# A change to a kernel

A Trainium2 kernel in raw Bass. Each change is traced through the code before it is run; then its result is given, and at the end why.

## The inputs

From the reference program:

~~~python
D_MODEL = 1024
BATCH = 1
SEQ = 512
DEPTH = 1
DEC_BATCH = 1
DEC_SEQ = 32
PAST_LEN = 128
CHUNK = 64
N_HEADS = D_MODEL // 128
HEAD_DIM = 64
V_DIM = 2 * HEAD_DIM
QK_WIDTH = N_HEADS * 2 * HEAD_DIM
V_WIDTH = N_HEADS * V_DIM
ROT_DIM = HEAD_DIM // 4
ROPE_THETA = 500000.0
ATTN_SCALE = HEAD_DIM ** -0.5
Q_BLOCK = 128
POOL_WINDOWS = (2, 4, 8, 16)
N_POOL_GROUPS = 4
POOL_WIDTH = D_MODEL // 2
POOL_GROUP_DIM = POOL_WIDTH // N_POOL_GROUPS
POOL_BUF = max(POOL_WINDOWS) - 1
N_EXPERT_GROUPS = 4
EXPERTS_PER_GROUP = 4
N_EXPERTS = N_EXPERT_GROUPS * EXPERTS_PER_GROUP
EXPERT_TOP_K = 2
EXPERT_HIDDEN = D_MODEL // 2
IN_WIDTH = POOL_WIDTH + 2 * QK_WIDTH + V_WIDTH + 2 * D_MODEL
IN_SPLITS = (POOL_WIDTH, POOL_WIDTH + QK_WIDTH, POOL_WIDTH + 2 * QK_WIDTH, POOL_WIDTH + 2 * QK_WIDTH + V_WIDTH)
RMS_EPS = 1e-6
kernel_name = 'hybrid_pool_diffattn_hiermoe_stream_step'
~~~

The reference program's inputs, by name, type and shape:

~~~text
x_prompt: float32 [1, 512, 1024]
x_sample: float32 [1, 32, 1024]
cache_k: float32 [1, 1, 128, 8, 128]
cache_v: float32 [1, 1, 128, 8, 128]
state_pool: float32 [1, 1, 15, 512]
norm_mix_g: float32 [1, 1024]
w_in: float32 [1, 1024, 5632]
b_gate: float32 [1, 2048]
lambda_q1: float32 [1, 64]
lambda_k1: float32 [1, 64]
lambda_q2: float32 [1, 64]
lambda_k2: float32 [1, 64]
subln_g: float32 [1, 128]
pool_w: float32 [1, 4, 128, 128]
pool_scale: float32 [1, 512]
w_pool_branch: float32 [1, 512, 1024]
w_attn_branch: float32 [1, 1024, 1024]
w_out: float32 [1, 1024, 1024]
norm_ffn_g: float32 [1, 1024]
w_router_group: float32 [1, 1024, 4]
b_router_group: float32 [1, 4]
w_router_expert: float32 [1, 4, 1024, 4]
b_router_expert: float32 [1, 4, 4]
w_expert_gate: float32 [1, 16, 1024, 512]
w_expert_up: float32 [1, 16, 1024, 512]
w_expert_down: float32 [1, 16, 512, 1024]
final_norm_g: float32 [1024]
~~~

## The kernel

This version passes the check below. Parts that the changes do not touch are left out, as marked.

~~~python
import math
from contextlib import ExitStack
import concourse.bass as bass
import numpy as np
from concourse import mybir
F32 = mybir.dt.float32
F32R = mybir.dt.float32r
I32 = mybir.dt.int32
ALU = mybir.AluOpType
ACT = mybir.ActivationFunctionType
AX = mybir.AxisListType
P = 128
D = 1024
KD = D // P
SEQ, DEC, PAST = 512, 32, 128
TOK = SEQ + DEC
HALF = TOK // 2
NT = 5
LAST = P - DEC
HEADS, HD, CHUNK = 8, 64, 64
POOLW, NG, GD, BUF = 512, 4, 128, 15
WINDOWS = (2, 4, 8, 16)
EPS = 1e-6
SCALE = HD ** -0.5
LAM_INIT = 0.8 - 0.6 * math.exp(-0.3 * 0)
ROT, THETA = 16, 500000.0
EXPERTS, EG, EPG, HID = 16, 4, 4, 512
Q0, GATE0 = POOLW, POOLW + 3 * D
NEG = -1e30
CLAMP, BIG_SCALE, BIG_SUM = 1.5e18, 2.0 ** -70, 2.0 ** 116
TILES_PER_EXPERT = -(-TOK // P)
ROWS = TILES_PER_EXPERT * EXPERTS
NO_ROW = 2048
UW = BUF + SEQ + BUF + DEC
US = BUF + SEQ + BUF
SLOT = 1024
RA, S, RM = 4, 4, 24
C_ID, C_COS, C_SIN, C_INV, C_TRI, C_ONE = 0, 128, 288, 448, 508, 636
C_IOTA, C_VAL, C_LIST, C_STEP, C_TILE, C_NONE, C_SLOT, C_W = (
# ... lines 40 to 47 left out
    for col, f in ((C_COS, np.cos), (C_SIN, np.sin)):
# ... lines 49 to 67 left out
def build(nc, a, o):
    base0 = nc.sbuf_base
    base0 = (base0 + 63) // 64 * 64
    K = 1024
    ends = [0]
    def at(name, off, shape, dt=F32):
        n = int(np.prod(shape[1:])) * 4
        ends[0] = max(ends[0], off + n)
        return nc.alloc_sbuf_tensor_at(name, shape, dt, offset=base0 + off)
    def region(off):
        pos = [off]
        def take(name, shape, dt=F32):
            t = at(name, pos[0], shape, dt)
            pos[0] += (int(np.prod(shape[1:])) * 4 + 31) // 32 * 32
            return t
        take.pos = pos
        return take
    with ExitStack() as ctx:
        sem = lambda n: ctx.enter_context(nc.semaphore(n))
        wh = at("wh", 0, [P, S, SLOT], F32R)
        wl = at("wl", 16 * K, [P, S, SLOT], F32R)
# ... lines 89 to 115 left out
        HR = 58 * K + 64
        assert small.pos[0] <= HR, small.pos[0]
        hr = region(HR)
        qkv = hr("qkv", [P, NT, 384])
        E = [hr("E0", [P, 2, 384]), hr("E1", [P, 2, 512])]
        qh = hr("qh", [P, TOK], F32R)
        ql = hr("ql", [P, TOK], F32R)
        kh = hr("kh", [P, SEQ], F32R)
        kl = hr("kl", [P, SEQ], F32R)
        kth = hr("kth", [P, 2 * P], F32R)
        ktl = hr("ktl", [P, 2 * P], F32R)
        vh = hr("vh", [P, NT + 1, P], F32R)
        vl = hr("vl", [P, NT + 1, P], F32R)
        ath = hr("ath", [P, 4, P], F32R)
        atl = hr("atl", [P, 4, P], F32R)
        assert hr.pos[0] <= 99 * K, hr.pos[0]
        r0 = region(HR)
        sq = r0("sq", [P, 2, D])
        xn = r0("xn", [P, 2, D])
        r1 = region(HR)
        dd = r1("dd", [P, NG, TOK])
        ddh = r1("ddh", [P, NG, TOK], F32R)
        ddl = r1("ddl", [P, NG, TOK], F32R)
        B1 = r1("B1", [P, NG, UW])
        r2 = region(HR)
        mh = r2("mh", [P, KD, TOK], F32R)
# ... lines 142 to 161 left out
        hTh = at("hTh", 119 * K, [P, KD, TOK], F32R)
        hTl = at("hTl", 136 * K, [P, KD, TOK], F32R)
        mA = at("mA", 153 * K, [P, KD, TOK])
        U = at("U", 153 * K, [P, NG, UW])
# ... lines 166 to 199 left out
        ps = ctx.enter_context(nc.psum_tensor("ps", [P, 8, 512], F32))
        h2d = nc.dram_tensor("h2_rows", [TOK, D], F32, kind="Internal").ap()
        yd = nc.dram_tensor("expert_rows", [2 * TOK, D], F32, kind="Internal").ap()
# ... lines 203 to 213 left out
        acc_mm, acc_ev, rope_done, vhi_done, vlo_done, ckv_in, kv_out = (sem(n) for n in (
            "acc_mm", "acc_ev", "rope_done", "vhi_done", "vlo_done", "ckv_in", "kv_out"))
        tr_mm, tr_hi, tr_lo, sc_mm, nb_done, exp_done, am_done, ta_mm, ath_done, atl_done, av_mm, av_ev = (
            sem(n) for n in ("tr_mm", "tr_hi", "tr_lo", "sc_mm", "nb_done", "exp_done", "am_done", "ta_mm",
                             "ath_done", "atl_done", "av_mm", "av_ev"))
        an_done, at_mm, at_hi, at_lo = sem("an_done"), sem("at_mm"), sem("at_hi"), sem("at_lo")
        ab_sum, ab_hi, ab_lo, o_mm, o_ev = (sem(n) for n in (
            "ab_sum", "ab_hi", "ab_lo", "o_mm", "o_ev"))
        gb_in, h2_done, h2_mm, h2_ev, lg_mm, gd_done, ge_done, sel_done, pos_mm, hot_done, ls_mm, id_done, xg_clear = (
            sem(n) for n in ("gain_in", "h2_done", "h2_mm", "h2_ev", "lg_mm", "gd_done", "ge_done",
                             "sel_done", "pos_mm", "hot_done", "list_mm", "id_done", "xg_clear"))
        eps_done, warm_chain = sem("eps_done"), sem("warm_chain")
        cum_done, gb_mm, gb_ev, gate_done = sem("cum_done"), sem("gate_mm"), sem("gate_ev"), sem("gate_done")
        sp_go = sem("sp_go")
        m_raw = [sem(f"m_raw{i}") for i in range(RM)]
        m_hi, m_lo, m_mm, p_ch, p_go, xg_mm, xg_hi, xg_lo = (sem(n) for n in (
            "m_hi", "m_lo", "m_mm", "pool_chain", "pool_go", "xg_mm", "xg_hi", "xg_lo"))
        si_done, hid_done, hid_mm, hid_hi, hid_lo, y_ev = (sem(n) for n in (
            "silu_done", "hid_done", "hid_mm", "hid_hi", "hid_lo", "y_ev"))
        g_in = [sem(f"gather_in{i}") for i in range(2)]
        y_out = [sem(f"y_out{i}") for i in range(2)]
# ... lines 235 to 239 left out
        col = lambda t: slice(P * t, P * t + P) if t < 4 else slice(TOK - P, TOK)
        w_in = a["w_in"][0]
        def columns(w, c0, rows0, rows=4):
            return w[rows0 * P:(rows0 + rows) * P, c0:c0 + 256].rearrange("(k p) n -> p k n", p=P)
        ws, jobs = [], []
        def job(stage, i, views):
            jobs.append((stage, i, list(range(len(ws), len(ws) + len(views)))))
            ws.extend(views)
# ... lines 248 to 261 left out
        NCH = O0 + 8
        LAST_ROWS, MAP = (next(j for j, (s, i, _) in enumerate(jobs) if (s, i) == v) for v in (("last", 0), ("pl", 1)))
# ... lines 264 to 266 left out
        WH = 768
        FINAL = (0, 4, 1, 2, 3)
        HALVES = (slice(0, HD), slice(HD, P))
        GATE_BLOCKS = {0: (2,), 2: (3,), 3: (4,), 4: (5,)}
        def words(n):
            if n < H0:
                return 512 if n == jobs[MAP][2][0] else SLOT
            return WH if n < GB0 else SLOT
        def later_source(n):
            if n < AB0:
                m, q = divmod(n - GB0, 2)
                return columns(w_in, GATE0 + D + 256 * m, 4 * q)
            if n < O0:
                m, q = divmod(n - AB0, 2)
                return columns(a["w_attn_branch"][0], 256 * m, 4 * q)
            m, q = divmod(n - O0, 4)
            return a["w_out"][0][2 * P * q:2 * P * (q + 1), 512 * m:512 * (m + 1)].rearrange("(k p) n -> p k n", p=P)
        def head_source(h, k):
            return w_in[P * k:P * (k + 1), Q0:Q0 + 3 * D].rearrange(
                "p (s h c) -> p s h c", s=3, h=HEADS)[:, :, h, :]
        def arrival(n):
            return raw_in[n % RA], 16 * sum(1 for m in range(n + 1) if m % RA == n % RA and not H0 <= m < GB0)
        def raw_view(n, src):
            d = rawA[:, n % RA, 0:words(n)]
            return d.rearrange("p (k n) -> p k n", k=src.shape[1])
# ... lines 292 to 294 left out
        def split_slot(n):
            if n < O0 + S:
                return wh[:, n % S, :], wl[:, n % S, :]
            i, j = divmod(n - O0 - S, 2)
            return woh[i][:, j, :], wol[i][:, j, :]
# ... lines 300 to 306 left out
            def load(n, src):
                if n >= RA:
                    sp.wait_ge(lo_done, n - RA + 1)
                sp.dma_start(raw_view(n, src), src).then_inc(raw_in[n % RA], 16)
# ... lines 311 to 334 left out
            def load_head(n, h, q):
                sp.wait_ge(lo_done, n - RA + 1)
                sp.sem_inc(sp_go, 1)
                for k in range(2):
                    d = rawA[:, (H0 + q) % RA, 384 * k:384 * k + 384].rearrange("p (s c) -> p s c", s=3)
                    sp.dma_start(d, head_source(h, 2 * q + k)).then_inc(raw_h[(H0 + q) % RA], 16)
# ... lines 341 to 361 left out
            def head_out(g):
                sp.wait_ge(rope_done, g + 1)
                sp.sem_inc(sp_go, 1)
                for j, (dp, ds) in enumerate(((new_k, new_ks), (new_v, new_vs))):
                    c = slice(P * (j + 1), P * (j + 2))
                    sp.dma_start(dp[:, g, :].rearrange("(t p) c -> p t c", p=P), qkv[:, 0:4, c]).then_inc(kv_out, 16)
                    sp.dma_start(ds[:, g, :], qkv[LAST:P, 4, c]).then_inc(kv_out, 16)
# ... lines 369 to 380 left out
            def moe_load(slot, e, c):
                d = rawM[:, slot, :]
                if c < 8:
                    half, q = divmod(c, 4)
                    d = d.rearrange("p (k m n) -> p k m n", k=2, m=2)
                    for m in range(2):
                        src = moe_src[m][e, 2 * P * q:2 * P * (q + 1), 256 * half:256 * (half + 1)]
                        sp.dma_start(d[:, :, m, :], src.rearrange("(k p) n -> p k n", p=P)).then_inc(m_raw[slot], 16)
                else:
                    sp.dma_start(d, moe_src[2][e, P * (c - 8):P * (c - 7), :]).then_inc(m_raw[slot], 16)
# ... lines 391 to 407 left out
            def next_load(slot, e, c, n):
                sp.wait_ge(m_lo, n - RM + 1)
                sp.sem_inc(sp_go, 1)
                moe_load(slot, e, c)
# ... lines 412 to 441 left out
            def y_out_rows(t):
                dst, r = (o["y_prompt"][0, t * P:(t + 1) * P], slice(0, P)) if t < 4 else (o["y_sample"][0], slice(LAST, P))
                sp.dma_start(dst, ob[r, t, :]).then_inc(f_out, 16)
# ... lines 445 to 458 left out
        def _(pool):
            def gather(i, par, copies):
                pool.tensor_copy(idn[:, par:par + 1], idi[:, bass.ds(i, 1)]).then_inc(p_ch, 1)
                pool.wait_ge(p_ch, copies)
                pool.sem_inc(p_go, 1)
                pool.indirect_dma_start(xg[:, par, :], None, h2d[:, :],
                                        bass.IndirectOffsetOnAxis(ap=idn[:, par:par + 1], axis=0),
                                        bounds_check=TOK - 1, oob_is_err=False).then_inc(g_in[par], 16)
            def scatter(i, par):
                pool.wait_ge(y_ev, 2 * i + 3)
                pool.sem_inc(p_go, 1)
                pool.tensor_copy(ydn[:, par:par + 1], ydi[:, bass.ds(i, 1)]).then_inc(p_ch, 1)
                pool.wait_ge(p_ch, 2 * i + 4)
                pool.sem_inc(p_go, 1)
                pool.indirect_dma_start(yd[:, :], bass.IndirectOffsetOnAxis(ap=ydn[:, par:par + 1], axis=0),
                                        yb[:, par, :], None, bounds_check=2 * TOK - 1, oob_is_err=False).then_inc(y_out[par], 16)
            for t in range(NT):
                pool.wait_ge(h2_done, t + 1)
                if t < 4:
                    pool.dma_start(h2d[t * P:(t + 1) * P], hb[:, t % 2, :]).then_inc(y_out[t % 2], 16)
                else:
                    pool.dma_start(h2d[SEQ:TOK], hb[LAST:P, t % 2, :]).then_inc(y_out[t % 2], 16)
            pool.wait_ge(o_mm, NT)
            pool.memset(xg[:], 0.0).then_inc(xg_clear, 1)
# ... lines 483 to 488 left out
            def pair(ip):
                for par in range(2):
                    i = 2 * ip + par
                    pool.wait_ge(xg_mm, i + 1)
                    pool.sem_inc(p_go, 1)
                    gather(i + 2, par, 2 * i + 3)
                    scatter(i, par)
# ... lines 496 to 506 left out
        def _(act):
            def hi(n, w=None):
                if H0 <= n < GB0:
                    act.wait_ge(raw_h[n % RA], 32 * ((n - H0) // 4 + 1))
# ... lines 511 to 518 left out
                w = words(n)
                nc.scalar.activation(split_slot(n)[0][:, 0:w], rawA[:, n % RA, 0:w], ACT.Copy).then_inc(hi_done, 1)
            split = [0]
            def split_to(n):
                while split[0] <= n:
                    hi(split[0])
                    split[0] += 1
            def root(rows, t, scratch, done):
                roots[0] += 1
                nc.scalar.activation(scratch, x[rows, t, :], ACT.Square, accum_out=rsx[rows, t:t + 1]).then_inc(ach, 1)
                act.wait_ge(ach, roots[0])
                nc.scalar.activation(rsx[rows, t:t + 1], rsx[rows, t:t + 1], ACT.Sqrt, scale=1.0 / D,
                                     bias=eps[rows]).then_inc(done, 1)
            roots, every, warms = [0], slice(0, P), [0]
            def warm(function):
                warms[0] += 1
                if warms[0] > 1:
                    act.wait_ge(warm_chain, warms[0] - 1)
                nc.scalar.activation(warmed[:], eps[:], function).then_inc(warm_chain, 1)
            act.wait_ge(eps_done, 1)
            warm(ACT.Sqrt)
            for t in range(NT):
                act.wait_ge(x_in[t], 16 if t < 4 else 32)
                root(every, t, sq[:, t % 2, :], rt_done)
            for t in range(NT):
                act.wait_ge(xt_mm, t + 1)
                b, n0, c0 = 2 * (t % 4), P if t < 4 else DEC, P * t
                v = ps[:, b:b + 2, :].rearrange("p b (k n) -> p b k n", k=4)[:, :, :, P - n0:P]
                nc.scalar.activation(hTh[:, :, c0:c0 + n0].rearrange("p (b k) n -> p b k n", b=2), v,
                                     ACT.Copy).then_inc(xt_hi, 1)
                split_to(t - 1)
            act.wait_ge(st_mm, 1)
            act.wait_ge(pad_done, 1)
            nc.scalar.activation(U[:, :, BUF + SEQ:US], ps[:, 2, :].rearrange("p (g n) -> p g n", g=4)[:, :, 0:BUF],
                                 ACT.Copy).then_inc(st_ev, 1)
            act.wait_ge(lam_s, 1)
            nc.scalar.activation(lame[:], lame[:], ACT.Exp).then_inc(lam_e, 1)
            act.wait_ge(w_small, 14 * 16)
            for j, (stage, i, chunks) in enumerate(jobs):
# ... lines 558 to 567 left out
                if stage == "u":
                    n1 = SEQ - HALF
                    nc.scalar.activation(U[:, 2 * i:2 * i + 2, BUF:BUF + HALF], acc[:, :, 0, :], ACT.Copy)
                    nc.scalar.activation(U[:, 2 * i:2 * i + 2, BUF + HALF:BUF + SEQ], acc[:, :, 1, 0:n1], ACT.Copy)
                    nc.scalar.activation(U[:, 2 * i:2 * i + 2, US:UW], acc[:, :, 1, n1:HALF], ACT.Copy).then_inc(ws_act, 1)
                elif stage == "gA":
                    for c in range(2):
# ... lines 575 to 577 left out
                    if i == 1:
                        act.wait_ge(pool_done, 1)
                        nc.scalar.activation(ddh[:], dd[:], ACT.Copy).then_inc(dh_done, 1)
                elif stage == "last":
                    nc.scalar.activation(pst[96:P, :, :], ps[96:P, b:b + 2, :], ACT.Copy).then_inc(ws_act, 1)
                elif stage == "pl":
                    for c in range(2):
# ... lines 585 to 588 left out
            def hi_head(q, n, rnd, w=WH):
                sl = (H0 + q) % S
                if w == WH:
                    act.wait_ge(raw_h[sl], 32 * (rnd + 1))
                else:
                    act.wait_ge(*arrival(n))
                act.wait_ge(mm_done, n - S + 1)
                nc.scalar.activation(wh[:, sl, 0:w], rawA[:, sl, 0:w], ACT.Copy).then_inc(hi_done, 1)
            def evacuate(h):
                for t in range(NT):
                    if t < 4:
                        act.wait_ge(acc_mm, 4 * h + t + 1)
                    else:
                        act.wait_ge(mm_done, H0 + 4 * h + 4)
                    if t == 0 and not (isinstance(h, int) and h == 0):
                        act.wait_ge(kv_out, 64 * h)
                        act.wait_ge(tr_lo, 2 * h)
                        act.wait_ge(vlo_done, h)
                    nc.scalar.activation(qkv[:, t, :], ps[:, t, 0:384], ACT.Copy).then_inc(acc_ev, 1)
            def step(g, s):
                if s >= 2:
                    act.wait_ge(av_mm, NT * g + s - 1)
                    nc.scalar.activation(bsq[:], ps[:, 7, 0:P], ACT.Square, scale=BIG_SCALE,
                                         accum_out=ssb[:, s - 2, bass.ds(g, 1)])
                    nc.scalar.activation(att[:, s - 2, g, :], ps[:, 7, 0:P], ACT.Copy).then_inc(av_ev, 1)
                if 1 <= s <= NT:
                    kb = s if s < NT else 2
                    act.wait_ge(ta_mm, NT * g + s)
                    nc.scalar.activation(ath[:, 0:kb, :], ps[:, 7, 0:kb * P].rearrange("p (k n) -> p k n", k=kb),
                                         ACT.Copy).then_inc(ath_done, 1)
                if s < NT:
                    n = P * (s + 1) if s < 4 else 2 * P
                    act.wait_ge(nb_done, NT * g + s + 1)
                    if s >= 2:
                        act.wait_ge(ta_mm, NT * g + s - 1)
                    elif not (isinstance(g, int) and g == 0):
                        act.wait_ge(ta_mm, NT * g)
                    for m in range(2):
                        ins = nc.scalar.activation(E[s % 2][:, m, 0:n], ps[:, 5 + m, 0:n], ACT.Exp,
                                                   bias=nb[:, s % 2, m:m + 1], scale=SCALE,
                                                   accum_out=esum[:, s % 2, m:m + 1])
                    ins.then_inc(exp_done, 1)
            def attend(g, nxt, gate_blocks={}):
                act.wait_ge(acc_ev, NT * (g + 1))
                if not (isinstance(g, int) and g == 0):
                    act.wait_ge(av_mm, NT * g)
                act.wait_ge(ckv_in, 32 * (g + 1))
                nc.scalar.activation(vh[:, 0:NT, :], qkv[:, :, 2 * P:3 * P], ACT.Copy)
                nc.scalar.activation(vh[:, NT, :], ckv[:, 1, :], ACT.Copy).then_inc(vhi_done, 1)
                act.wait_ge(tr_mm, 2 * g + 1)
                nc.scalar.activation(qh[:, 0:SEQ], ps[:, 5, :], ACT.Copy)
                nc.scalar.activation(kh[:], ps[:, 6, :], ACT.Copy).then_inc(tr_hi, 1)
                act.wait_ge(tr_mm, 2 * g + 2)
                nc.scalar.activation(qh[:, SEQ:TOK], ps[:, 7, LAST:P], ACT.Copy)
                nc.scalar.activation(kth[:], ps[:, 7, P:3 * P], ACT.Copy).then_inc(tr_hi, 1)
                nxt(3)
                nxt(4)
                for s in range(NT):
                    for b in gate_blocks.get(s, ()):
                        gate_block(b)
                    step(g, s)
                    if s == 2:
                        nxt(5)
                    if s == 4:
                        nxt(6)
            def gate_block(b):
                if b % 2:
                    act.wait_ge(mm_done, GB0 + b + 1)
                else:
                    act.wait_ge(gb_mm, b // 2 + 1)
                nc.scalar.activation(gate[:, b, :].rearrange("p (h n) -> p h n", h=2),
                                     ps[:, 2 * (b % 2):2 * (b % 2) + 2, 0:HALF], ACT.Copy).then_inc(gb_ev, 1)
            split_to(H0 + 6)
            act.wait_ge(out_done, 32)
            evacuate(0)
            def head(h, w_next=WH):
                n = H0 + 4 * h
                if not (isinstance(h, int) and h == 1):
                    step(h - 2, NT)
                    step(h - 2, NT + 1)
                attend(h - 1, lambda k: hi_head(k % 4, n + k, h + k // 4, WH if k == 3 else w_next))
                evacuate(h)
# ... lines 671 to 687 left out
            for t in range(NT):
# ... lines 689 to 691 left out
                nc.scalar.activation(hTh[:, :, c0:c0 + n0].rearrange("p (b k) n -> p b k n", b=2), v,
                                     ACT.Copy, scale=sbg[:, 0:1]).then_inc(at_hi, 1)
            split_to(AB0 + 3)
            for c in range(KD):
                if c == 0:
                    act.wait_ge(gb_ev, KD)
                nc.scalar.activation(gate[:, c, :], gate[:, c, :], ACT.Sigmoid, bias=bg[:, KD + c:KD + c + 1]).then_inc(gate_done, 1)
            for m in range(4):
                split_to(AB0 + 2 * m + 4)
                act.wait_ge(ab_sum, m + 1)
                nc.scalar.activation(mh[:, 2 * m:2 * m + 2, :], mA[:, 2 * m:2 * m + 2, :], ACT.Copy).then_inc(ab_hi, 1)
            split_to(NCH - 1)
            for t in range(NT):
# ... lines 705 to 711 left out
                nc.scalar.activation(h2T[:].rearrange("p (b k) n -> p b k n", b=2),
                                     ps[:, 4:6, :].rearrange("p b (k n) -> p b k n", k=4), ACT.Copy).then_inc(h2_ev, 1)
            act.wait_ge(gd_done, 1)
            nc.scalar.activation(rt[:, 8:13, :], rt[:, 8:13, :], ACT.Exp).then_inc(ge_done, 1)
            warm(ACT.Silu)
            def m_hi_split(n, par, c, rnd, first=False):
                slot = 12 * par + c
                act.wait_ge(m_raw[slot], (32 if c < 8 else 16) * (rnd + 1))
                if first:
                    act.wait_ge(o_mm, NT)
                else:
                    act.wait_ge(m_mm, n - S + 2)
                nc.scalar.activation(wh[:, c % S, :], rawM[:, slot, :], ACT.Copy).then_inc(m_hi, 1)
            def rows_hi(i, par):
                act.wait_ge(xg_mm, i + 1)
                nc.scalar.activation(xh[:].rearrange("p (b k) n -> p b k n", b=2),
                                     ps[:, 2:4, :].rearrange("p b (k n) -> p b k n", k=4), ACT.Copy).then_inc(xg_hi, 1)
            def item(ip, par):
                i = 2 * ip + par
                n0 = 24 * ip + 12 * par
                def ahead(c):
                    if c < 12:
                        m_hi_split(n0 + c, par, c, ip)
                    else:
                        m_hi_split(n0 + c, 1 - par, c - 12, ip + par)
                for c in range(3, 7):
                    ahead(c)
                for half in range(2):
# ... lines 740 to 745 left out
                    nc.scalar.activation(hh[:, 2 * half:2 * half + 2, :],
                                         ps[:, 4, 256 * half:256 * half + 256].rearrange("p (k n) -> p k n", k=2),
                                         ACT.Copy).then_inc(hid_hi, 1)
                    for c in ((9,) if half == 0 else (11, 12)):
                        ahead(c)
# ... lines 751 to 755 left out
                for b in range(2):
                    nc.scalar.activation(yb[:, par, 512 * b:512 * b + 512], ps[:, 5 + b, :], ACT.Copy).then_inc(y_ev, 1)
            for c in range(3):
                m_hi_split(c, 0, c, 0, first=True)
# ... lines 760 to 771 left out
            def scaled(t):
                act.wait_ge(f_inv, t + 1)
                nc.scalar.activation(ob[:, t, :], x[:, t, :], ACT.Copy, scale=rsx[:, t:t + 1]).then_inc(f_scaled, 1)
            for j, t in enumerate(FINAL):
                act.wait_ge(f_sum, j + 1)
# ... lines 777 to 782 left out
        def _(dve):
            V = nc.vector
            links = [0]
            def link(ins, base=0):
                links[0] += 1
                ins.then_inc(dch, 1)
                dve.wait_ge(dch, base + links[0])
            def lo(n):
                dve.wait_ge(hi_done, n + 1)
                w = words(n)
                h, l = split_slot(n)
                V.tensor_tensor(l[:, 0:w], rawA[:, n % RA, 0:w], h[:, 0:w].bitcast(F32),
                                ALU.subtract).then_inc(lo_done, 1)
            split = [0]
            def split_to(n):
                while split[0] <= n:
                    lo(split[0])
                    split[0] += 1
            V.memset(eps[:], EPS).then_inc(eps_done, 1)
            V.memset(U[:, :, 0:BUF], 0.0).then_inc(pad_done, 1)
            V.memset(idi[:, ROWS:ROWS + 2], 0)
            dve.wait_ge(gb_in, 16)
            def rows_lo(t):
                b, n0, c0 = 2 * (t % 4), P if t < 4 else DEC, P * t
                v = ps[:, b:b + 2, :].rearrange("p b (k n) -> p b k n", k=4)[:, :, :, P - n0:P]
                oh = hTh[:, :, c0:c0 + n0].bitcast(F32).rearrange("p (b k) n -> p b k n", b=2)
                ol = hTl[:, :, c0:c0 + n0].rearrange("p (b k) n -> p b k n", b=2)
                return v, oh, ol
            for t in range(NT + 1):
                if t < NT:
                    dve.wait_ge(rt_done, t + 1)
                    link(V.reciprocal(rsx[:, t:t + 1], rsx[:, t:t + 1]))
                    if t >= 2:
                        dve.wait_ge(xt_mm, t - 1)
                    V.scalar_tensor_tensor(out=xn[:, t % 2, :], in0=x[:, t, :], scalar=rsx[:, t:t + 1], in1=gb[:],
                                           op0=ALU.mult, op1=ALU.mult).then_inc(xn_done, 1)
                if t:
                    dve.wait_ge(xt_hi, t)
                    v, oh, ol = rows_lo(t - 1)
                    V.tensor_tensor(ol, v, oh, ALU.subtract).then_inc(xt_lo, 1)
                    split_to(t - 2)
            dve.wait_ge(w_small, 14 * 16)
            for i in range(2):
                ins = V.scalar_tensor_tensor(out=lamv[:, 2 * i, :], in0=lamv[:, 2 * i, :], scalar=1.0,
                                             in1=lamv[:, 2 * i + 1, :], op0=ALU.mult, op1=ALU.mult,
                                             accum_out=lame[:, i:i + 1])
            ins.then_inc(lam_s, 1)
            V.tensor_scalar(sbg[:], sbg[:], 1.0 - LAM_INIT, None, ALU.mult)
            dve.wait_ge(lam_e, 1)
            V.scalar_tensor_tensor(out=nlam[:], in0=lame[:, 1:2], scalar=-LAM_INIT, in1=lame[:, 0:1],
                                   op0=ALU.add, op1=ALU.subtract).then_inc(lam_done, 1)
            def pool_steps():
                dve.wait_ge(ws_act, 2)
# ... lines 836 to 857 left out
            for j, (stage, i, chunks) in enumerate(jobs):
# ... lines 859 to 865 left out
                if stage == "last":
                    dve.wait_ge(dh_done, 1)
                    V.tensor_tensor(ddl[:], dd[:], ddh[:].bitcast(F32), ALU.subtract).then_inc(dl_done, 1)
                if stage == "pl":
                    dve.wait_ge(ws_act, count(act_jobs, j))
# ... lines 871 to 881 left out
                                    gate[:, 2 * i:2 * i + 2, :].rearrange("p c (h n) -> p c h n", h=2),
                                    ALU.mult).then_inc(ws_dve, 1)
            def lo_head(q, n, w=WH):
                sl = (H0 + q) % S
                dve.wait_ge(hi_done, n + 1)
                V.tensor_tensor(wl[:, sl, 0:w], rawA[:, sl, 0:w], wh[:, sl, 0:w].bitcast(F32),
                                ALU.subtract).then_inc(lo_done, 1)
            per_head = 1 + 6 * NT
            per_tail = 6
            def step(g, s, lk):
                if 1 <= s <= NT:
                    t = s - 1
                    n = P * (t + 1) if t < 4 else 2 * P
                    dve.wait_ge(exp_done, NT * g + s)
                    lk(V.reciprocal(rinv[:, t % 2, :], esum[:, t % 2, :]))
                    V.tensor_tensor(rinv[:, t % 2, 1:2], rinv[:, t % 2, 1:2], nlam[:], ALU.mult)
                    a0, a1 = E[t % 2][:, 0, 0:n], E[t % 2][:, 1, 0:n]
                    lk(V.tensor_scalar(a0, a0, rinv[:, t % 2, 0:1], None, ALU.mult))
                    V.scalar_tensor_tensor(out=a0, in0=a1, scalar=rinv[:, t % 2, 1:2], in1=a0,
                                           op0=ALU.mult, op1=ALU.add).then_inc(am_done, 1)
                if s < NT:
                    n = P * (s + 1) if s < 4 else 2 * P
                    dve.wait_ge(sc_mm, NT * g + s + 1)
                    unseen = ps[0:HD, 5:7, n - CHUNK:n] if s < 4 else ps[:, 5:7, 0:LAST]
                    lk(V.memset(unseen, NEG))
                    lk(V.tensor_reduce(mx[:, s % 2, :], ps[:, 5:7, 0:n], AX.X, ALU.max))
                    V.tensor_scalar(nb[:, s % 2, :], mx[:, s % 2, :], -SCALE, None, ALU.mult).then_inc(nb_done, 1)
                if 1 <= s <= NT:
                    kb = s if s < NT else 2
                    dve.wait_ge(ath_done, NT * g + s)
                    V.tensor_tensor(atl[:, 0:kb, :], ps[:, 7, 0:kb * P].rearrange("p (k n) -> p k n", k=kb),
                                    ath[:, 0:kb, :].bitcast(F32), ALU.subtract).then_inc(atl_done, 1)
                if s >= 2:
                    dve.wait_ge(av_ev, NT * g + s - 1)
                    lk(V.tensor_scalar(asq[:], att[:, s - 2, g, :], CLAMP, -CLAMP, ALU.min, ALU.max))
                    ins = V.scalar_tensor_tensor(out=asq[:], in0=asq[:], scalar=1.0,
                                                 in1=asq[:], op0=ALU.mult, op1=ALU.mult,
                                                 accum_out=ssa[:, s - 2, bass.ds(g, 1)])
                    lk(ins)
            def rope(g, lk):
                v = qkv[:, :, 0:256].rearrange("p t (g d) -> p t g d", g=4)
                x1, x2 = v[:, :, :, 0:8], v[:, :, :, 8:16]
                cos = cst[:, C_COS:C_COS + 160].rearrange("p (t g d) -> p t g d", t=NT, g=4)
                sin = cst[:, C_SIN:C_SIN + 160].rearrange("p (t g d) -> p t g d", t=NT, g=4)
                tmp = [rot[:, r, :].rearrange("p (t g d) -> p t g d", t=NT, g=4) for r in range(4)]
                dve.wait_ge(acc_ev, NT * (g + 1))
                V.tensor_tensor(tmp[0], x1, cos, ALU.mult)
                V.tensor_tensor(tmp[1], x2, sin, ALU.mult)
                V.tensor_tensor(tmp[2], x2, cos, ALU.mult)
                lk(V.tensor_tensor(tmp[3], x1, sin, ALU.mult))
                V.tensor_tensor(x1, tmp[0], tmp[1], ALU.subtract)
                V.tensor_tensor(x2, tmp[2], tmp[3], ALU.add).then_inc(rope_done, 1)
            def attend(g, nxt, lk):
                dve.wait_ge(vhi_done, g + 1)
                V.tensor_tensor(vl[:, 0:NT, :], qkv[:, :, 2 * P:3 * P], vh[:, 0:NT, :].bitcast(F32), ALU.subtract)
                V.tensor_tensor(vl[:, NT, :], ckv[:, 1, :], vh[:, NT, :].bitcast(F32), ALU.subtract).then_inc(vlo_done, 1)
                dve.wait_ge(tr_hi, 2 * g + 1)
                V.tensor_tensor(ql[:, 0:SEQ], ps[:, 5, :], qh[:, 0:SEQ].bitcast(F32), ALU.subtract)
                V.tensor_tensor(kl[:], ps[:, 6, :], kh[:].bitcast(F32), ALU.subtract).then_inc(tr_lo, 1)
                dve.wait_ge(tr_hi, 2 * g + 2)
                V.tensor_tensor(ql[:, SEQ:TOK], ps[:, 7, LAST:P], qh[:, SEQ:TOK].bitcast(F32), ALU.subtract)
                V.tensor_tensor(ktl[:], ps[:, 7, P:3 * P], kth[:].bitcast(F32), ALU.subtract).then_inc(tr_lo, 1)
                nxt(3)
                nxt(4)
                for s in range(NT):
                    step(g, s, lk)
                    if s == 2:
                        nxt(5)
                    if s == 4:
                        nxt(6)
            dve.wait_ge(lam_done, 1)
            dve.wait_ge(out_done, 32)
            split_to(H0 + 6)
            d1 = links[0] + per_head - per_tail
            def head(h, w_next=WH):
                n = H0 + 4 * h
                first = isinstance(h, int) and h == 1
                base = 0 if first else d1 + per_head * (h - 2)
                if not first:
                    links[0] = 0
                lk = lambda ins: link(ins, base)
                if not first:
                    step(h - 2, NT, lk)
                rope(h - 1, lk)
                if not first:
                    step(h - 2, NT + 1, lk)
                attend(h - 1, lambda k: lo_head(k % 4, n + k, WH if k == 3 else w_next), lk)
                assert links[0] == (d1 if first else per_head)
            head(1)
            with dve.Fori(2, HEADS - 1) as h:
                head(h)
            head(HEADS - 1, SLOT)
            links[0] = d1 + per_head * (HEADS - 2)
            split[0] = GB0 + 3
            step(HEADS - 2, NT, link)
            rope(HEADS - 1, link)
            step(HEADS - 2, NT + 1, link)
            attend(HEADS - 1, lambda k: split_to({3: GB0 + 3, 4: GB0 + 5, 5: GB0 + 7, 6: AB0 + 1}[k]), link)
            step(HEADS - 1, NT, link)
            step(HEADS - 1, NT + 1, link)
            big, one = BIG_SUM / (BIG_SCALE ** -2), 2.0 ** 128 * BIG_SCALE ** 2
            link(V.tensor_scalar(fin[:], ssb[:], big, None, ALU.is_ge))
            link(V.tensor_scalar(isb[:], ssb[:], one, 2.0 ** -40 * BIG_SCALE ** -2 / P, ALU.min, ALU.mult))
            link(V.tensor_tensor(isb[:], isb[:], fin[:], ALU.mult))
# ... lines 986 to 993 left out
            for t in range(NT + 1):
# ... lines 995 to 997 left out
                if t:
                    dve.wait_ge(at_hi, t)
                    v, oh, ol = rows_lo(t - 1)
                    V.scalar_tensor_tensor(out=ol, in0=v, scalar=sbg[:, 0:1], in1=oh, op0=ALU.mult,
                                           op1=ALU.subtract).then_inc(at_lo, 1)
            for m in range(4):
                b = 4 * (m % 2)
# ... lines 1005 to 1009 left out
                link(V.tensor_tensor(four(gt[:]), acc, four(gate[:, 2 * m:2 * m + 2, :]), ALU.mult))
                V.tensor_tensor(mA[:, 2 * m:2 * m + 2, :], mA[:, 2 * m:2 * m + 2, :], gt[:], ALU.add).then_inc(ab_sum, 1)
                dve.wait_ge(ab_hi, m + 1)
                V.tensor_tensor(ml[:, 2 * m:2 * m + 2, :], mA[:, 2 * m:2 * m + 2, :],
                                mh[:, 2 * m:2 * m + 2, :].bitcast(F32), ALU.subtract).then_inc(ab_lo, 1)
            split_to(NCH - 1)
            dve.wait_ge(gb_in, 32)
# ... lines 1017 to 1035 left out
            def first_max(src, n, m, onehot, scratch):
                link(V.tensor_reduce(m, src, AX.X, ALU.max))
                link(V.tensor_tensor(scratch, src, bc(m, n), ALU.is_equal))
                link(V.tensor_tensor(scratch, scratch, iota[:, :, 0:n], ALU.mult))
                link(V.tensor_reduce(rt[:, 15, :], scratch, AX.X, ALU.min))
                link(V.tensor_tensor(onehot, iota[:, :, 0:n], bc(rt[:, 15, :], n), ALU.is_equal))
# ... lines 1042 to 1095 left out
                def ahead(c):
                    slot = (12 * par + c) % RM
                    dve.wait_ge(m_hi, n0 + c + 1)
                    V.tensor_tensor(wl[:, c % S, :], rawM[:, slot, :], wh[:, c % S, :].bitcast(F32),
                                    ALU.subtract).then_inc(m_lo, 1)
# ... lines 1101 to 1117 left out
            def rows(i):
                dve.wait_ge(xg_hi, i + 1)
                V.tensor_tensor(xl[:].rearrange("p (b k) n -> p b k n", b=2),
                                ps[:, 2:4, :].rearrange("p b (k n) -> p b k n", k=4),
                                xh[:].bitcast(F32).rearrange("p (b k) n -> p b k n", b=2), ALU.subtract).then_inc(xg_lo, 1)
# ... lines 1123 to 1157 left out
        def _(pe):
            T = nc.tensor
            def three(out, sh, sl, mh_, ml_, start, stop, **kw):
                T.matmul(out, sh, mh_, start=start, stop=False, **kw)
                T.matmul(out, sh, ml_, start=False, stop=False, **kw)
                return T.matmul(out, sl, mh_, start=False, stop=stop, **kw)
# ... lines 1164 to 1224 left out
            def project(h, j):
# ... lines 1226 to 1229 left out
                wc = slice(384 * k, 384 * k + 384)
                for t in range(NT):
                    if j == 0:
                        if isinstance(h, int) and h == 0:
                            if t == 0:
                                pe.wait_ge(ws_act, len(act_jobs))
                                pe.wait_ge(ws_dve, len(dve_jobs))
                        else:
                            pe.wait_ge(acc_ev, NT * (h - 1) + t + 1)
                    ins = three(ps[:, t, 0:384], hTh[:, j, col(t)], hTl[:, j, col(t)], wh[:, sl, wc], wl[:, sl, wc],
                                j == 0, j == KD - 1)
                    if j == KD - 1 and t < 4:
                        ins.then_inc(acc_mm, 1)
                if k == 1:
                    ins.then_inc(mm_done, 1)
            def turn(g):
                pe.wait_ge(rope_done, g + 1)
                if not (isinstance(g, int) and g == 0):
                    pe.wait_ge(exp_done, NT * g)
                for m in range(2):
# ... lines 1250 to 1258 left out
            def scores(g, t):
                if t == 0:
                    pe.wait_ge(tr_lo, 2 * (g + 1))
                else:
                    pe.wait_ge(exp_done, NT * g + t)
                n = P * (t + 1) if t < 4 else 2 * P
                for low_q, low_k in ((False, False), (True, False), (False, True)):
                    for m, r in enumerate(HALVES):
                        keys = (kl if low_k else kh)[r, 0:n] if t < 4 else (ktl if low_k else kth)[r, :]
                        ins = T.matmul(ps[:, 5 + m, 0:n], (ql if low_q else qh)[r, col(t)], keys,
                                       start=not (low_q or low_k), stop=low_k)
                ins.then_inc(sc_mm, 1)
            def turn_probs(g, t):
                pe.wait_ge(am_done, NT * g + t + 1)
                if t:
                    pe.wait_ge(av_ev, NT * g + t)
                for kb in range(t + 1 if t < 4 else 2):
                    ins = T.transpose(ps[:, 7, P * kb:P * kb + P], E[t % 2][:, 0, P * kb:P * kb + P], id_m)
                ins.then_inc(ta_mm, 1)
            def values(g, t):
                pe.wait_ge(atl_done, NT * g + t + 1)
                vs = range(t + 1) if t < 4 else (4, NT)
                for kb, v in enumerate(vs):
                    ins = three(ps[:, 7, 0:P], ath[:, kb, :], atl[:, kb, :], vh[:, v, :], vl[:, v, :],
                                kb == 0, kb == len(vs) - 1)
                ins.then_inc(av_mm, 1)
            def attend_step(g, s):
                if s >= 2:
                    values(g, s - 2)
                if s < NT:
                    scores(g, s)
                if 1 <= s <= NT:
                    turn_probs(g, s - 1)
            for j in range(KD):
                project(0, j)
            def head(h):
                for j in range(2):
                    project(h, j)
                    if not (isinstance(h, int) and h == 1):
                        attend_step(h - 2, NT + j)
                turn(h - 1)
                project(h, 2)
                for s in range(NT):
                    attend_step(h - 1, s)
                    project(h, s + 3)
# ... lines 1304 to 1307 left out
            def gate_block(b):
                if b < 2:
                    pe.wait_ge(acc_ev, NT * (HEADS - 1) + 2 * b + 2)
                else:
                    pe.wait_ge(gb_ev, b - 1)
# ... lines 1313 to 1332 left out
                attend_step(HEADS - 1, s)
            gate_block(6)
            attend_step(HEADS - 1, NT)
            attend_step(HEADS - 1, NT + 1)
            gate_block(7)
            for t in range(NT):
                pe.wait_ge(an_done, t + 1)
                if t == 0:
                    pe.wait_ge(acc_ev, NT * HEADS)
                if t < 2:
                    pe.wait_ge(gb_ev, KD - 1 + t)
                if t == 2:
                    pe.wait_ge(exp_done, NT * HEADS)
                if t == 3:
                    pe.wait_ge(av_ev, NT * HEADS)
                if t == 4:
                    pe.wait_ge(at_lo, 1)
                for k in range(KD):
                    ins = T.transpose(ps[:, 2 * (t % 4) + k // 4, P * (k % 4):P * (k % 4 + 1)], att[:, t, k, :], id_m)
# ... lines 1352 to 1357 left out
            def turn_rows(t):
                pe.wait_ge(h2_done, t + 1)
                if t:
                    pe.wait_ge(h2_ev, t)
                for k in range(KD):
                    ins = T.transpose(ps[:, 4 + k // 4, P * (k % 4):P * (k % 4 + 1)], hb[:, t % 2, P * k:P * k + P], id_m)
                ins.then_inc(h2_mm, 1)
            def logits(t):
                pe.wait_ge(h2_ev, t + 1)
                for k in range(KD):
                    ins = T.matmul(ps[:, 6, 20 * t:20 * t + 20], h2T[:, k, :], wr[:, k, :], start=(k == 0), stop=(k == KD - 1))
                ins.then_inc(lg_mm, 1)
# ... lines 1370 to 1405 left out
            def gathered(ip, par, i):
                pe.wait_ge(g_in[par], 16 * (ip + 1))
                pe.wait_ge(xg_lo, i)
                for k in range(KD):
                    ins = T.transpose(ps[:, 2 + k // 4, P * (k % 4):P * (k % 4 + 1)], xg[:, par, P * k:P * k + P], id_m)
                ins.then_inc(xg_mm, 1)
# ... lines 1412 to 1414 left out
                def up(c):
                    pe.wait_ge(m_lo, n0 + c + 1)
                    for kk in range(2):
                        k = 2 * (c % 4) + kk
                        wc = slice(512 * kk, 512 * kk + 512)
                        ins = three(ps[:, c // 4, :], xh[:, k, :], xl[:, k, :], wh[:, c % S, wc], wl[:, c % S, wc],
                                    k == 0, k == KD - 1)
                    ins.then_inc(m_mm, 1)
                def turn_hidden(half):
                    pe.wait_ge(hid_done, 2 * i + half + 2)
                    for k in range(2 * half, 2 * half + 2):
                        ins = T.transpose(ps[:, 4, P * k:P * k + P], hid[:, P * k:P * k + P], id_m)
                    ins.then_inc(hid_mm, 1)
                def down(k):
                    c = 8 + k
                    pe.wait_ge(m_lo, n0 + c + 1)
                    for b in range(2):
                        wc = slice(512 * b, 512 * b + 512)
                        ins = three(ps[:, 5 + b, :], hh[:, k, :], hl[:, k, :], wh[:, c % S, wc], wl[:, c % S, wc],
                                    k == 0, k == 3)
                    ins.then_inc(m_mm, 1)
# ... lines 1436 to 1462 left out
_INS = ["x_prompt", "x_sample", "cache_k", "cache_v", "state_pool", "norm_mix_g", "w_in", "b_gate", "lambda_q1",
# ... lines 1464 to 1466 left out
_OUTS = [("y_prompt", (1, SEQ, D)), ("y_sample", (1, DEC, D)),
# ... lines 1468 to 1471 left out
def kernel(**inputs):
# ... lines 1473 to 1479 left out
    for name in _INS + ["cst"]:
        v = arrays[f"in_{name}"]
        a[name] = nc.dram_tensor(f"in_{name}", v.shape, F32, kind="ExternalInput").ap()
    for name, shape in _OUTS:
        o[name] = nc.dram_tensor(f"out_{name}", shape, F32, kind="ExternalOutput").ap()
# ... lines 1485 to 1488 left out
~~~

## The check

Each version is built for the chip and then run in the instruction-level simulator with its race detector on. The run must end, and the outputs must be finite and agree with the reference within bounds. A version can fail by a data race, a semaphore race, a deadlock, NaN or inf, wrong values, a read of memory that it has not written, or a refusal by the build. The simulator fills memory that was never written with NaN and refuses most reads of bytes that still belong to an earlier tile.

## Change 1, to the kernel above

~~~diff
--- before.py
+++ after.py
@@ -129,6 +129,9 @@
         ath = hr("ath", [P, 4, P], F32R)
         atl = hr("atl", [P, 4, P], F32R)
         assert hr.pos[0] <= 99 * K, hr.pos[0]
+        dec = at("dec", 94 * K, [P, 2 * DEC * (KD + 1)], F32R)
+        dec_lo = dec[:, 2 * DEC:].rearrange("p (k n) -> p k n", k=KD)[:, :, 0:DEC]
+        dec_hi = dec[:, 2 * DEC:].rearrange("p (k n) -> p k n", k=KD)[:, :, DEC:2 * DEC]
         r0 = region(HR)
         sq = r0("sq", [P, 2, D])
         xn = r0("xn", [P, 2, D])
@@ -222,7 +225,7 @@
         gb_in, h2_done, h2_mm, h2_ev, lg_mm, gd_done, ge_done, sel_done, pos_mm, hot_done, ls_mm, id_done, xg_clear = (
             sem(n) for n in ("gain_in", "h2_done", "h2_mm", "h2_ev", "lg_mm", "gd_done", "ge_done",
                              "sel_done", "pos_mm", "hot_done", "list_mm", "id_done", "xg_clear"))
-        eps_done, warm_chain = sem("eps_done"), sem("warm_chain")
+        eps_done, warm_chain, dec_done = sem("eps_done"), sem("warm_chain"), sem("dec_done")
         cum_done, gb_mm, gb_ev, gate_done = sem("cum_done"), sem("gate_mm"), sem("gate_ev"), sem("gate_done")
         sp_go = sem("sp_go")
         m_raw = [sem(f"m_raw{i}") for i in range(RM)]
@@ -544,6 +547,8 @@
                 act.wait_ge(xt_mm, t + 1)
                 b, n0, c0 = 2 * (t % 4), P if t < 4 else DEC, P * t
                 v = ps[:, b:b + 2, :].rearrange("p b (k n) -> p b k n", k=4)[:, :, :, P - n0:P]
+                if t == 4:
+                    nc.scalar.activation(dec_hi.rearrange("p (b k) n -> p b k n", b=2), v, ACT.Copy)
                 nc.scalar.activation(hTh[:, :, c0:c0 + n0].rearrange("p (b k) n -> p b k n", b=2), v,
                                      ACT.Copy).then_inc(xt_hi, 1)
                 split_to(t - 1)
@@ -633,6 +638,7 @@
                 if not (isinstance(g, int) and g == 0):
                     act.wait_ge(av_mm, NT * g)
                 act.wait_ge(ckv_in, 32 * (g + 1))
+                act.wait_ge(dec_done, g + 1)
                 nc.scalar.activation(vh[:, 0:NT, :], qkv[:, :, 2 * P:3 * P], ACT.Copy)
                 nc.scalar.activation(vh[:, NT, :], ckv[:, 1, :], ACT.Copy).then_inc(vhi_done, 1)
                 act.wait_ge(tr_mm, 2 * g + 1)
@@ -800,6 +806,7 @@
                     split[0] += 1
             V.memset(eps[:], EPS).then_inc(eps_done, 1)
             V.memset(U[:, :, 0:BUF], 0.0).then_inc(pad_done, 1)
+            V.memset(dec[:, 0:2 * DEC].bitcast(F32), 0.0)
             V.memset(idi[:, ROWS:ROWS + 2], 0)
             dve.wait_ge(gb_in, 16)
             def rows_lo(t):
@@ -819,6 +826,8 @@
                 if t:
                     dve.wait_ge(xt_hi, t)
                     v, oh, ol = rows_lo(t - 1)
+                    if t == NT:
+                        V.tensor_tensor(dec_lo.rearrange("p (b k) n -> p b k n", b=2), v, oh, ALU.subtract)
                     V.tensor_tensor(ol, v, oh, ALU.subtract).then_inc(xt_lo, 1)
                     split_to(t - 2)
             dve.wait_ge(w_small, 14 * 16)
@@ -888,7 +897,7 @@
                                 ALU.subtract).then_inc(lo_done, 1)
             per_head = 1 + 6 * NT
             per_tail = 6
-            def step(g, s, lk):
+            def step(g, s, lk, join=None):
                 if 1 <= s <= NT:
                     t = s - 1
                     n = P * (t + 1) if t < 4 else 2 * P
@@ -899,6 +908,8 @@
                     lk(V.tensor_scalar(a0, a0, rinv[:, t % 2, 0:1], None, ALU.mult))
                     V.scalar_tensor_tensor(out=a0, in0=a1, scalar=rinv[:, t % 2, 1:2], in1=a0,
                                            op0=ALU.mult, op1=ALU.add).then_inc(am_done, 1)
+                if join is not None:
+                    join_sample(join)
                 if s < NT:
                     n = P * (s + 1) if s < 4 else 2 * P
                     dve.wait_ge(sc_mm, NT * g + s + 1)
@@ -918,13 +929,17 @@
                                                  in1=asq[:], op0=ALU.mult, op1=ALU.mult,
                                                  accum_out=ssa[:, s - 2, bass.ds(g, 1)])
                     lk(ins)
+            def join_sample(g):
+                dve.wait_ge(acc_ev, NT * (g + 1))
+                V.tensor_tensor(qkv[LAST:P, 4, :], ps[2 * DEC:LAST, 4, 0:384], qkv[LAST:P, 4, :],
+                                ALU.add).then_inc(dec_done, 1)
             def rope(g, lk):
                 v = qkv[:, :, 0:256].rearrange("p t (g d) -> p t g d", g=4)
                 x1, x2 = v[:, :, :, 0:8], v[:, :, :, 8:16]
                 cos = cst[:, C_COS:C_COS + 160].rearrange("p (t g d) -> p t g d", t=NT, g=4)
                 sin = cst[:, C_SIN:C_SIN + 160].rearrange("p (t g d) -> p t g d", t=NT, g=4)
                 tmp = [rot[:, r, :].rearrange("p (t g d) -> p t g d", t=NT, g=4) for r in range(4)]
-                dve.wait_ge(acc_ev, NT * (g + 1))
+                dve.wait_ge(dec_done, g + 1)
                 V.tensor_tensor(tmp[0], x1, cos, ALU.mult)
                 V.tensor_tensor(tmp[1], x2, sin, ALU.mult)
                 V.tensor_tensor(tmp[2], x2, cos, ALU.mult)
@@ -960,8 +975,10 @@
                 if not first:
                     links[0] = 0
                 lk = lambda ins: link(ins, base)
-                if not first:
-                    step(h - 2, NT, lk)
+                if first:
+                    join_sample(h - 1)
+                else:
+                    step(h - 2, NT, lk, h - 1)
                 rope(h - 1, lk)
                 if not first:
                     step(h - 2, NT + 1, lk)
@@ -973,7 +990,7 @@
             head(HEADS - 1, SLOT)
             links[0] = d1 + per_head * (HEADS - 2)
             split[0] = GB0 + 3
-            step(HEADS - 2, NT, link)
+            step(HEADS - 2, NT, link, HEADS - 1)
             rope(HEADS - 1, link)
             step(HEADS - 2, NT + 1, link)
             attend(HEADS - 1, lambda k: split_to({3: GB0 + 3, 4: GB0 + 5, 5: GB0 + 7, 6: AB0 + 1}[k]), link)
@@ -1236,8 +1253,15 @@
                                 pe.wait_ge(ws_dve, len(dve_jobs))
                         else:
                             pe.wait_ge(acc_ev, NT * (h - 1) + t + 1)
-                    ins = three(ps[:, t, 0:384], hTh[:, j, col(t)], hTl[:, j, col(t)], wh[:, sl, wc], wl[:, sl, wc],
-                                j == 0, j == KD - 1)
+                            if t == 4:
+                                pe.wait_ge(dec_done, h)
+                    if t < 4:
+                        ins = three(ps[:, t, 0:384], hTh[:, j, col(t)], hTl[:, j, col(t)], wh[:, sl, wc], wl[:, sl, wc],
+                                    j == 0, j == KD - 1)
+                    else:
+                        both = dec[:, 2 * DEC * j:2 * DEC * j + P]
+                        T.matmul(ps[:, t, 0:384], both, wh[:, sl, wc], start=j == 0, stop=False)
+                        ins = T.matmul(ps[:, t, 0:384], both, wl[:, sl, wc], start=False, stop=j == KD - 1)
                     if j == KD - 1 and t < 4:
                         ins.then_inc(acc_mm, 1)
                 if k == 1:
@@ -1339,6 +1363,7 @@
                 pe.wait_ge(an_done, t + 1)
                 if t == 0:
                     pe.wait_ge(acc_ev, NT * HEADS)
+                    pe.wait_ge(dec_done, HEADS)
                 if t < 2:
                     pe.wait_ge(gb_ev, KD - 1 + t)
                 if t == 2:
~~~

### Trace

1. The diff, hunk by hunk.
- Allocation: `dec` [P, 576] F32R at 94K, with views `dec_lo` and `dec_hi`.
- Semaphore `dec_done`.
- ACT setup, t == 4: an extra copy of `v` into `dec_hi`.
- ACT `attend`: wait on `dec_done` before the `vh` copy.
- DVE setup: memset of `dec[:, 0:64]`; at t == NT, `dec_lo` is written.
- DVE `step`: optional `join`. New `join_sample` adds ps bank 4 rows 64:96 into `qkv` rows 96:128, tile 4.
- DVE `rope`: `acc_ev` wait replaced by `dec_done`. `head` and the tail pass the join.
- PE `project`: t == 4 uses `dec` as stationary, two matmuls; extra `dec_done` wait at j == 0.
- PE tail: `dec_done >= HEADS` at t == 0 of the att transposes.

2. Does `dec` overlap its neighbours? HR = 59456. The hr sizes are 7680+3072+4096+2176·2+2048·2+1024·2+3072·2+2048·2 = 35584, so hr ends at 95040. `dec` starts at 96256 and takes 576·4 = 2304, ending at 98560, below 101376 (99K). For r1: 3·8704 + 4·574·4 = 26112+9184 = 35296, ending at 94752. r0 ends at 75840. None touches it. `hTh` begins at 119K. Buffers on lines 142 to 161 and the rest are left out. Those belonging to later stages would be a hazard only if written before project(7, 7) is done, and nothing printed does that.

3. Layout. `dec[:, 64:]` is 512 columns, viewed as 8 blocks of 64: `dec_lo` in 0:32 of each, `dec_hi` in 32:64. `both = dec[:, 64*j:64*j+128]`.
- j=0: columns 0:64 zero, 64:96 lo_0, 96:128 hi_0.
- j=1: columns 64:192: lo_0, hi_0, lo_1, hi_1.
- j=7: columns 448:576, the exact end.
So output rows 64:96 accumulate lo_j·(wh+wl), and rows 96:128 accumulate hi_j·(wh+wl). Their sum is the earlier three products plus lo·wl, which is only more exact. Values agree.

4. Are all bytes of `dec` written before PE reads? The zeros come from DVE near its start, `dec_hi` from ACT before the instruction carrying `.then_inc(xt_hi, 1)`, and `dec_lo` from DVE before the one carrying `.then_inc(xt_lo, 1)`. The Trainium skill's PSUM page calls the ScalarE and VectorE queues strict FIFO, and an increment attached to an engine instruction fires on completion. project(0, 0) waits `ws_dve` at len(dve_jobs) and `ws_act` at len(act_jobs) at t == 0, both raised by instructions after these writes. For j = 0 every byte is therefore written and ordered. `dec_lo` reads `oh` from `hTh` after `xt_hi >= 5`; `dec_hi` has the same source and function, so lo and hi match.

5. Rows 0:96 of bank 4 used to be prompt tokens and are now lo_{j-1}·W_j and hi_{j-1}·W_j sums. Does anyone use them? `evacuate` copies them to `qkv[:, 4]`, and rope rotates them. Queries take `qh[:, SEQ:TOK]` from `ps[:, 7, LAST:P]` only, and columns 416:512 come from tile 3. Scores for t = 4 mask `ps[:, 5:7, 0:LAST]` with NEG, so keys 0:96 have probability exp(-huge) = 0. `vh` rows 0:96 of tile 4 are then multiplied by zero, and they are finite. The output takes `qkv[LAST:P, 4, c]`. The stray rows never reach a result.

6. The join operands: in0 is PSUM at start partition 64, in1 and out are SBUF at 96, 32 partitions each, fp32. The VectorE page of the Trainium skill gives the quadrant hang and the compiler refusal for SBUF inputs that start differently. Here only one input is in SBUF, and only one is in PSUM, so neither rule applies. The output is exactly in1, element for element, with no shifted overlap.

7. PSUM bank 4 ordering. Join g waits `acc_ev >= 5(g+1)`, after ACT's fifth copy, which itself waited `mm_done >= H0+4g+4`. The next PE write to bank 4 is project(g+1, 0), t == 4, waiting `dec_done >= g+1`. For h=1: 1. For h=4: 4, raised by join 3. For h=7: 7. After project(7), bank 4 is next used by the att transposes at t = 2, behind `dec_done >= 8`, raised by join 7 in the tail. Score traffic stays in 5:7 and gate blocks in 0:3. No two engines meet in bank 4.

8. qkv ordering. DVE join writes, then rope reads the same bytes on the same engine; the skill says program order is not enough there. `dve.wait_ge(dec_done, g + 1)` closes it. It also covers the removed `acc_ev` wait, since join waited for it. ACT's `vh` copy waits `dec_done`; DVE's `vl` follows `vhi_done`; PE's turn and SP's `head_out` follow `rope_done`. The next `evacuate` first waits `kv_out`, `tr_lo` and `vlo_done`, and ACT has already seen `dec_done`. Ordered throughout.

9. Can the new PE wait deadlock? In trip h, PE stops in project(h, 0), t = 4, until join h-1. For h = 1 join is the first thing DVE does in `head`, needing only evacuate(0). For h = 4, DVE does the first block of step(2, 5): `exp_done >= 15`, two links, `am_done`. exp_done 15 comes from ACT step(2, 4), fed by PE attend_step(2, 4) in PE head(3), already issued. Then join needs acc_ev 20 from evacuate(3), whose inputs are project(3, 7), SP output and earlier DVE work. The join stands before `dve.wait_ge(ath_done, NT*g + s)`, which would need PE's turn_probs after project(4, 0). That placement avoids the cycle. ACT's step(2, 5) starts with `av_mm`, raised by PE after project(4, 0), and join does not depend on it. The last trip, step(6, 5) with join 7, follows evacuate(7), and PE's remaining work is not waiting on it until the end. No cycle.

10. Counts: join is not linked, so `assert links[0] == (d1 if first else per_head)` holds (a head adds 31 links, and 25 for h = 1). `dec_done` is incremented once per head by DVE only: head(1) gives 1, the loop with h = 2..6 gives 2..6, head(7) gives 7, the tail gives 8. `wait_ge` with one incrementing engine cannot be met by another's increments. `join_sample` is defined before any call of `step`.

11. Legality of the matmuls: stationary 128 F32R columns, moving 384 columns, one bank of 1536 bytes. start is at j == 0 only and stop at j == 7 on the second. `ins` is the second matmul, so `mm_done` still marks the last one. The memset goes through `.bitcast(F32)` on an F32R tensor; it writes zeros, exact in either format. Whether the builder objects to such a writer for an F32R operand, the Trainium skill does not say. This remains the one open build question.

12. Weighing. Space, bytes, ordering, bank use and progress all close. The riskiest new access is the join's read of bank 4 and write of `qkv` rows 96:128, closed by `pe.wait_ge(dec_done, h)` on one side and `dve.wait_ge(dec_done, g + 1)` on the other. The remaining doubt is a builder check on the bitcast memset or the shifted partitions. The forecast is a pass.

Verdict before the run: it passes the check (chance of passing: 80 in 100).

### Result

The version passed the check. It also gave the right result on a Trainium2 chip.

## Why change 1 passed

A near version deadlocked:

~~~text
DeadlockException: Deadlock detected!
simulate(): machine quiescent with 10 timeline(s) still parked — deadlock:
  Core 0: DVE waits for ACT, ACT waits for PE, PE waits for DVE.
  The program has branches, so an instruction said to be still to come may never run.
  Core 0: DVE is stuck at I-2629 (TensorTensor, kernel.py:921): ath_done (Sem155) is 4 and must be >= 5. ACT I-1418 (Activation, kernel.py:622) would add 1, but comes 5 instructions after I-7553, where ACT is stuck; 15 more instructions would add to it.
[cut]
~~~

From that version to this one:

~~~diff
--- before.py
+++ after.py
@@ -898,5 +898,5 @@
             per_head = 1 + 6 * NT
             per_tail = 6
-            def step(g, s, lk):
+            def step(g, s, lk, join=None):
                 if 1 <= s <= NT:
                     t = s - 1
@@ -909,4 +909,6 @@
                     V.scalar_tensor_tensor(out=a0, in0=a1, scalar=rinv[:, t % 2, 1:2], in1=a0,
                                            op0=ALU.mult, op1=ALU.add).then_inc(am_done, 1)
+                if join is not None:
+                    join_sample(join)
                 if s < NT:
                     n = P * (s + 1) if s < 4 else 2 * P
@@ -928,4 +930,8 @@
                                                  accum_out=ssa[:, s - 2, bass.ds(g, 1)])
                     lk(ins)
+            def join_sample(g):
+                dve.wait_ge(acc_ev, NT * (g + 1))
+                V.tensor_tensor(qkv[LAST:P, 4, :], ps[2 * DEC:LAST, 4, 0:384], qkv[LAST:P, 4, :],
+                                ALU.add).then_inc(dec_done, 1)
             def rope(g, lk):
                 v = qkv[:, :, 0:256].rearrange("p t (g d) -> p t g d", g=4)
@@ -934,7 +940,4 @@
                 sin = cst[:, C_SIN:C_SIN + 160].rearrange("p (t g d) -> p t g d", t=NT, g=4)
                 tmp = [rot[:, r, :].rearrange("p (t g d) -> p t g d", t=NT, g=4) for r in range(4)]
-                dve.wait_ge(acc_ev, NT * (g + 1))
-                ins = V.tensor_tensor(qkv[LAST:P, 4, :], ps[2 * DEC:LAST, 4, 0:384], qkv[LAST:P, 4, :], ALU.add)
-                ins.then_inc(dec_done, 1)
                 dve.wait_ge(dec_done, g + 1)
                 V.tensor_tensor(tmp[0], x1, cos, ALU.mult)
@@ -973,6 +976,8 @@
                     links[0] = 0
                 lk = lambda ins: link(ins, base)
-                if not first:
-                    step(h - 2, NT, lk)
+                if first:
+                    join_sample(h - 1)
+                else:
+                    step(h - 2, NT, lk, h - 1)
                 rope(h - 1, lk)
                 if not first:
@@ -986,5 +991,5 @@
             links[0] = d1 + per_head * (HEADS - 2)
             split[0] = GB0 + 3
-            step(HEADS - 2, NT, link)
+            step(HEADS - 2, NT, link, HEADS - 1)
             rope(HEADS - 1, link)
             step(HEADS - 2, NT + 1, link)
~~~

The easiest place to break is progress around bank 4. In PE `head(h)`, `project(h, 0)` at t == 4 stops at `pe.wait_ge(dec_done, h)`, and only afterwards does PE issue `attend_step(h - 2, NT)`, which holds `turn_probs(h - 2, 4)`. That transposition leads to ACT's `ath_done`.

In the near version the join sat in `rope`, after all of `step(h - 2, NT, lk)`, including `dve.wait_ge(ath_done, NT * g + s)`. The message fits h = 2, g = 0: `ath_done` is 4 and must be >= 5. ACT is likely at `act.wait_ge(av_mm, NT * g + s - 1)`, and PE likely at `pe.wait_ge(dec_done, h)`; the message names the cycle but not those two waits.

Here `join_sample(join)` follows `am_done` and precedes the `ath_done` wait. It needs `acc_ev >= 10` for g = 1. That comes from `evacuate(1)`, which ACT issues at the end of `head(1)`, before its `step(0, NT)`. The first block needs `exp_done >= 5`, from `step(0, 4)`, also in `head(1)`. So `dec_done` reaches 2 without PE passing its wait. The rule comes from the code's in-order waits and the message.

Data is held by `dve.wait_ge(dec_done, g + 1)` before rope and by ACT's `dec_done` wait before `vh`.

The trace in hindsight. Step 9 decided it: the join stands before the `ath_done` wait, exactly what the near version lacked.
Step 9 is false at "PE's remaining work is not waiting on it until the end": `scores(7, 0)` waits `tr_lo` 16, which DVE raises in `attend(7)`, after join 7 and `rope(7)`. No cycle follows, since join 7 needs only `acc_ev` 40 and `exp_done` 35.
Step 5 is false at "now lo_{j-1}·W_j and hi_{j-1}·W_j sums" for rows 0:96: rows 64:96 hold lo_j·W_j, as step 3 says.
The pass settles the doubts on the bitcast memset and on the PSUM 64 to SBUF 96 join. Step 5 leans on the left-out body of `turn`, step 2 on left-out allocations.

To carry over. When a PSUM evacuation gains a second stage on another engine and PE waits for it before reusing the bank, check that this stage is issued before any wait on that engine that needs PE work placed after the reuse.
